# A change to a kernel

A Trainium2 kernel in Tile. Each change is traced through the code before it is run; then its result is given, and at the end why.

## The inputs

From the reference program:

~~~python
D_MODEL = 1024
BATCH = 1
SEQ = 512
DEPTH = 2
DEC_BATCH = 8
DEC_SEQ = 16
PAST_LEN = 256
CHUNK = 64
N_PREV_CHUNKS = 8
WINDOW = N_PREV_CHUNKS * CHUNK
BAND = (N_PREV_CHUNKS + 1) * CHUNK
N_HEADS = 8
HEAD_DIM = 64
ATTN_W = N_HEADS * HEAD_DIM
CONV_W = 512
CONV_K = 3
REL_CLIP = 128
N_REL = 2 * REL_CLIP + 1
D_FF = 2816
EPS = 1e-6
NEG_INF = -1e30
IN_COLS = 3 * CONV_W + 3 * ATTN_W + 2 * D_MODEL
kernel_name = "hybrid_shortconv_chunkband_macaron_step"
_drawn_inputs = setup_inputs
def setup_inputs(seed: int = 0) -> dict:
    key = jax.random.key(seed)
    ks = jax.random.split(key, 24)
    f32 = jnp.float32
    kv_rows = min(WINDOW, PAST_LEN)
    def nrm(k, shape, scale):
        return jax.random.normal(k, shape, f32) * scale
    def gain(k, shape):
        return 1.0 + 0.02 * jax.random.normal(k, shape, f32)
    return {
        "x_prompt": nrm(ks[0], (BATCH, SEQ, D_MODEL), 1.0),
        "x_sample": nrm(ks[1], (DEC_BATCH, DEC_SEQ, D_MODEL), 1.0),
        "cache_k": nrm(ks[2], (DEPTH, DEC_BATCH, kv_rows, N_HEADS, HEAD_DIM), 1.0),
        "cache_v": nrm(ks[3], (DEPTH, DEC_BATCH, kv_rows, N_HEADS, HEAD_DIM), 1.0),
        "state_conv": nrm(ks[4], (DEPTH, DEC_BATCH, CONV_K - 1, CONV_W), 1.0),
        "norm_ffn1": gain(ks[5], (DEPTH, D_MODEL)),
        "w_ffn1_gu": nrm(ks[6], (DEPTH, D_MODEL, 2 * D_FF), D_MODEL ** -0.5),
        "w_ffn1_down": nrm(ks[7], (DEPTH, D_FF, D_MODEL), D_FF ** -0.5),
        "norm_mix": gain(ks[8], (DEPTH, D_MODEL)),
        "w_in": nrm(ks[9], (DEPTH, D_MODEL, IN_COLS), D_MODEL ** -0.5),
        "b_gate": nrm(ks[10], (DEPTH, 2 * D_MODEL), 0.02),
        "w_conv": nrm(ks[11], (DEPTH, CONV_K, CONV_W), CONV_K ** -0.5),
        "rel_bias": nrm(ks[12], (DEPTH, N_HEADS, N_REL), 0.1),
        "w_conv_out": nrm(ks[13], (DEPTH, CONV_W, D_MODEL), CONV_W ** -0.5),
        "w_attn_out": nrm(ks[14], (DEPTH, ATTN_W, D_MODEL), ATTN_W ** -0.5),
        "w_o": nrm(ks[15], (DEPTH, D_MODEL, D_MODEL), D_MODEL ** -0.5),
        "norm_ffn2": gain(ks[16], (DEPTH, D_MODEL)),
        "w_ffn2_gu": nrm(ks[17], (DEPTH, D_MODEL, 2 * D_FF), D_MODEL ** -0.5),
        "w_ffn2_down": nrm(ks[18], (DEPTH, D_FF, D_MODEL), D_FF ** -0.5),
        "norm_final": gain(ks[19], (D_MODEL,)),
    }
def setup_inputs(seed=0):
    import zlib
    import numpy as np
    out = dict(_drawn_inputs(seed))
    spreads = {}
    factors = {'norm_ffn1': 3.304,
     'b_gate': 29.241,
     'rel_bias': 20.466,
     'norm_ffn2': 5.412,
     'norm_final': 8.049}
    for name, (base, spread) in spreads.items():
        noise = np.random.default_rng([zlib.crc32(name.encode()), seed]).standard_normal(out[name].shape)
        drawn = base * np.exp(spread * noise) if base else spread * noise
        out[name] = __import__('jax').numpy.asarray(drawn.astype(out[name].dtype))
    for name, factor in factors.items():
        out[name] = (out[name] * factor).astype(out[name].dtype)
    return out
~~~

## The kernel

This version passes the check below. Parts that the changes do not touch are left out, as marked.

~~~python
from contextlib import ExitStack
import numpy as np
import concourse.bass as bass
import concourse.tile as tile
from concourse import mybir
from concourse._compat import with_exitstack
from concourse.masks import make_identity
F32 = mybir.dt.float32
F32R = mybir.dt.float32r
AF = mybir.ActivationFunctionType
ALU = mybir.AluOpType
PSUM = bass.MemoryType.PSUM
P = 128
HP = P // 2
D = 1024
L = 2
SEQ = 512
NB = 8
TS = 16
T = SEQ + NB * TS
HT = T // 2
# ... lines 22 to 25 left out
CW = 512
FF = 2816
KT = D // P
FT = FF // P
FH = FT // 2
CT = CW // P
CHUNK = 64
CLIP = 128
CH = 1024
EPS = 1e-6
NEG = -1e30
USEG = 2 + TS
NP = KT // 2
# ... lines 39 to 41 left out
FEAT = 2 * P
GROUPS = (T - FEAT) // P
# ... lines 44 to 48 left out
SEVEN = {"co": (4, 5, 6, 7), "ao": (2, 3, 4, 5)}
# ... lines 50 to 58 left out
def chunk_at(name, j):
    at = 0
# ... lines 61 to 64 left out
def by_seven(name, j):
    at, n = chunk_at(name, j)
    return n == 4 and at + n < FT
def ffn_order(name):
    chunks, plain = FFNS[name]
    out, held, j0 = [], [], 0
    for n in chunks:
        ms = list(range(KT)) if held else []
        step = max(2, -(-KT // n))
        for j in range(j0, j0 + n):
            out.append(("std" if j < plain else "gu", j))
            if ms and by_seven(name, held[0]):
                for _ in range((ROWS if n > 2 else (1, 1)).count(j - j0)):
                    out.append(("rows", (ms[:4], held)))
                    ms = ms[4:]
            elif ms:
                out.append(("down", [(m, held) for m in ms[:step]]))
                ms = ms[step:]
        held = list(range(j0, j0 + n))
# ... lines 84 to 87 left out
def mixer_order():
# ... lines 89 to 92 left out
    gates = [mix(("g", m), ("g", m + 1)) for m in range(0, 2 * KT, 2)]
# ... lines 94 to 106 left out
        held = 0
# ... lines 108 to 129 left out
        held = 0
# ... lines 131 to 147 left out
def trunk(ctx: ExitStack, tc: tile.TileContext, xin, wst, small, pbias, samplebias, kcache, vcache, gfin,
          yout, yrows, ko, vo, co):
    nc = tc.nc
    PE, DVE, ACT, POOL, SP = nc.tensor, nc.vector, nc.scalar, nc.gpsimd, nc.sync
# ... lines 152 to 154 left out
    wp = ctx.enter_context(tc.tile_pool(name="wp", bufs=3))
    tp = ctx.enter_context(tc.tile_pool(name="tp", bufs=4))
    sp = ctx.enter_context(tc.tile_pool(name="sp", bufs=2))
    ps = ExitStack()
    banks = {}
    def layout(name, pairs):
        ps.close()
        banks.clear()
        for tag, n in (("acc", 2 * pairs), ("pr", 4 - 4 * pairs), ("att", 4)):
# ... lines 164 to 166 left out
    ORDERED = {mybir.EngineType.PE, mybir.EngineType.DVE, mybir.EngineType.Activation}
    def acc(name):
        return banks["acc"].tile([P, 2, 512], F32, tag="acc", name=name)
# ... lines 170 to 173 left out
    def tmp(name):
        return tp.tile([P, UW], F32, tag="t", name=name)[:, :T]
    def split(hi, lo, src):
        ACT.copy(hi, src)
        DVE.tensor_tensor(out=lo, in0=src, in1=hi.bitcast(F32), op=ALU.subtract)
# ... lines 179 to 187 left out
    inner, at = set(), 0
    for kind, units in stages():
        n = sum(2 if z in ("gu", "mix") else 1 for z in units)
        if kind == "ffn":
            inner.update(range(at + MARGIN[0], at + n - MARGIN[1]))
        at += n
    raws, ready = [], []
    sums, pool, spool = {}, [None], [None]
    lent, lean, at = {}, set(), 0
    for name, (_, units) in zip([f"{k}{l}" for l in range(L) for k in "amb"], stages()):
        ns = []
        for z in units:
            if z == "gu":
                ns.append(at)
            at += 2 if z in ("gu", "mix") else 1
        if name in LEAN:
            lean.update(ns[slice(*LEAN[name])])
    def lend(n):
        z = lent[n] = pool[0].tile([P, 2, HT], F32, tag="cap", name=f"lent{n}", bufs=6).rearrange(
            "p a b -> p (a b)")[:, h1]
        POOL.dma_start(z, wst[n][:, h1])
        POOL.dma_start(z, wst[n + 1][:, h1], accum_op=ALU.add)
    def load(i):
        while len(raws) <= i:
            n = len(raws)
            if n in inner and n % 4 == 3:
                raw = pool[0].tile([P, CH], F32, tag="raw", name=f"raw{n}", bufs=1)
            else:
                raw = wp.tile([P, CH], F32, tag="raw", name=f"raw{n}", bufs=3)
            raws.append(raw)
            SP.dma_start(raw, wst[n])
        return raws[i]
    def add(out, a, b, op=ALU.add):
        DVE.tensor_tensor(out=out, in0=a, in1=b, op=op)
    h1, h2 = slice(0, CH // 2), slice(CH // 2, CH)
    whole = slice(0, CH)
    sources = {}
    def source(i):
        if i >= len(slabs):
            return None
        if i not in sources:
            kind, n, arg = slabs[i]
            ra = load(n)
# ... lines 231 to 236 stand in the diff
                if arg == 1 and kind == "gu":
                    if n + 2 in lean:
                        lend(n + 2)
                    st = sums[n] = pool[0].tile([P, CH], F32, tag="s65", name=f"s65_{n}", bufs=1)
                    add(st[:, h2], rb[:, h1], rb[:, h2])
                    add(st[:, h1], st[:, h2], ra[:, h1])
                    sources[i] = [(st, whole)]
                elif arg == 1:
                    flush()
                    st = sums[n] = spool[0].tile([P, CH // 2], F32, tag="s6", name=f"s6_{n}", bufs=1)
# ... lines 247 to 250 left out
                elif arg == 2:
                    if kind == "gu" and n not in lean:
                        add(ra[:, h1], ra[:, h1], rb[:, h1])
                    add(ra[:, h2], sums.pop(n)[:, h1], ra[:, h2])
                    sources[i] = [(lent.pop(n), h1), (ra, h2)] if n in lean else [(ra, whole)]
# ... lines 256 to 259 left out
    def prep(i):
# ... lines 261 to 264 left out
        hi = wp.tile([P, CH], F32R, tag="whi", name=f"whi{i}", bufs=3)
        lo = wp.tile([P, CH], F32R, tag="wlo", name=f"wlo{i}", bufs=3)
        ready.append((hi, lo))
        o = 0
        for src, c in parts:
            d = slice(o, o + c.stop - c.start)
# ... lines 271 to 273 left out
    def flush():
        for lo, src, hi in pending:
            DVE.tensor_tensor(out=lo, in0=src, in1=hi.bitcast(F32), op=ALU.subtract)
        pending.clear()
# ... lines 278 to 289 left out
    def ahead():
        source(len(ready))
# ... lines 292 to 299 left out
    class Tiles:
        def __init__(self):
            self.cur = None
            self.at = self.n = 0
        def take(self):
            if self.at == self.n:
                self.cur, (kind, _, width) = slab(hold[0])
                assert kind == "plain"
                self.at, self.n = 0, width // P
            j = self.at
            self.at += 1
            return tuple(c[:, j * P : (j + 1) * P] for c in self.cur)
    tiles = Tiles()
    def soon():
        return tc.high_priority(offset=300)
    def seed(ps, m, scale):
        ACT.activation(two(ps), halves(x[m]), AF.Copy, scale=scale)
    def multiply(ps, ws, xs, first, last, seeded=False):
# ... lines 318 to 323 left out
    def steps(ps, ops, at=(), seeded=False):
# ... lines 325 to 330 left out
    def product(ps, ops, at=(), seeded=False):
# ... lines 332 to 359 left out
            raws.append(wp.tile([P, CH], F32, tag="raw", name="raw0", bufs=3))
# ... lines 361 to 363 left out
    def norm(name, goff, ssum, keep):
# ... lines 365 to 381 left out
        st.caps, st.rr = (keep.tile([P, T], F32, name=f"{n}{name}") for n in ("caps", "rr"))
# ... lines 383 to 389 left out
    class Stats:
# ... lines 391 to 398 left out
        def column(self, out, parts, c, start=True, stop=True):
            for i, z in enumerate(parts):
                for o in range(0, P, 32):
                    t = c * P + o
                    if self.halved:
                        t = o // HP * z.shape[1] // 2 + c * HP + o % HP
                    PE.matmul(out[o : o + 32], z[:, t : t + 32], ones[:, 0:1],
                              start=start and i == 0, stop=stop and i == len(parts) - 1)
# ... lines 407 to 415 left out
        def rows(ps, turned):
# ... lines 417 to 425 left out
    def scaled(out, ps, rr):
        DVE.tensor_tensor(out=halves(out), in0=two(ps), in1=halves(rr), op=ALU.mult)
    class Expand(Stats):
# ... lines 429 to 436 left out
        def final(self, m, square=True, late=False):
# ... lines 438 to 452 left out
            B = O[:, 3:5] if odd else E[:, 0:3:2]
# ... lines 454 to 459 left out
            else:
# ... lines 461 to 470 left out
                def rest():
                    ACT.copy(hi[:, 0:3], O[:, 0:3])
                    self.late.append((lo[:, 0:3], O[:, 0:3], hi[:, 0:3]))
                    if end:
                        self.flush()
# ... lines 476 to 494 left out
            hi, lo = (self.fp.tile([P, 7, HT], F32R, name=f"x{i}{n}", tag=f"x{i}{kp}") for i in ("hi", "lo"))
            self.ops.append((hi, lo))
            if kp % 2 == 0:
                self.side = [hp.tile([P, T], F32R, tag=f"h{i}", name=f"x2{i}{n}") for i in ("hi", "lo")]
# ... lines 499 to 505 left out
        def mixed(self, kp):
            n = f"{self.name}_{kp}"
            hi, lo = self.ops[kp]
            (e1, e2), (o1, o2) = ([x[2 * kp + i][:, c] for c in (slice(0, HT), slice(HT, T))] for i in range(2))
            ge, go = (sm[:, self.goff + 2 * kp + i :][:, 0:1] for i in range(2))
            no = less1[:, 2 * kp + 1 : 2 * kp + 2]
            E = self.fp.tile([P, 3, HT], F32, name=f"xe{n}", tag="even", bufs=1)
            def minus(out, a, g, b):
                DVE.scalar_tensor_tensor(out=out, in0=a, scalar=g, in1=b, op0=ALU.mult, op1=ALU.subtract)
            ACT.activation(E[:, 2], e2, AF.Copy, scale=ge)
            minus(E[:, 1], e1, ge, E[:, 2])
            self.flush()
            ACT.copy(hi[:, XT5], E[:, 1])
            self.late.append((lo[:, XT5], E[:, 1], hi[:, XT5]))
            yield
            self.flush()
            O = self.fp.tile([P, 5, HT], F32, name=f"xo{n}", tag="odd", bufs=1)
            minus(O[:, XN6], o2, no, E[:, 1])
            minus(O[:, XT4], o1, no, O[:, XN6])
            minus(O[:, XT7], o2, go, E[:, 2])
            ACT.copy(hi[:, 0:3], O[:, 0:3])
            self.late.append((lo[:, 0:3], O[:, 0:3], hi[:, 0:3]))
            yield
# ... lines 529 to 540 left out
        def square(self, m):
            if m == 0:
                ACT.activation(self.ssum, x[0], AF.Square)
            else:
                self.sq = tmp(f"sq{self.name}_{m}")
                ACT.activation(self.sq, x[m], AF.Square)
        def add(self):
            if self.sq is not None:
                add(self.ssum, self.ssum, self.sq)
            self.sq = None
        def total(self, ps):
            self.sums([self.ssum], ps)
        def root(self):
# ... lines 554 to 561 left out
    def opening(fp, name, goff, n, pairs, tails):
# ... lines 563 to 565 left out
        whi, wlo = (wp.tile([P, CH], F32R, tag=f"w{t}", name=f"w{t}0", bufs=3) for t in ("hi", "lo"))
# ... lines 567 to 575 left out
        mixed = [z for kp in range(NP) for z in [ex.mixed(kp)] * 2]
        made = {2: (0, 1, 2), 3: (3,), 4: (4,), 5: (5, 6), 6: (7,)}
        us, gs, ps = [], [], []
        def out(i):
            j, up = divmod(i, 2)
            if not up:
                gs.append(tmp(f"g{name}_{j}"))
                if j:
                    scaled(gs[j], ps[i], ex.rho)
                    ACT.activation(gs[j], gs[j], AF.Silu)
                else:
                    ACT.copy(halves(gs[j]), two(ps[i]))
                return
            u = tmp(f"u{name}_{j}") if j > 1 else fp.tile([P, T], F32, tag="cap", name=f"u{name}_{j}", bufs=6)
            us.append(u)
            if j:
                scaled(u, ps[i], ex.rho)
                DVE.tensor_tensor(out=u, in0=u, in1=gs[j], op=ALU.mult)
            else:
                ACT.copy(halves(u), two(ps[i]))
# ... lines 596 to 599 left out
        at = {2: {4: begun}, 3: {1: lambda: ex.spread([att(f"nbc{name}_{a}")[:, :HT] for a in range(2)])}}
# ... lines 601 to 637 left out
        ex.rest = None
# ... lines 639 to 676 left out
    held = []
# ... lines 678 to 787 left out
        DVE.tensor_tensor(out=g[:, t1], in0=pa, in1=rho[:, t1], op=ALU.mult)
        ACT.activation(g, g, AF.Silu, scale=-1.0)
# ... lines 790 to 810 left out
    class Pair:
# ... lines 812 to 814 left out
        def product(self, n, u, g, hi, lo, held=None):
            if self.E is None:
# ... lines 817 to 819 left out
                at, kinds = slice(0, 2), (X11, XT5)
            else:
                z = self.O = self.fp.tile([P, 5, HT], F32, name=f"do{n}", tag="odd", bufs=1)
                DVE.tensor_tensor(out=z[:, 3:5], in0=halves(u), in1=halves(g), op=ALU.mult)
                at, kinds = slice(3, 5), (X21, X22)
# ... lines 825 to 839 left out
            hi, lo = (hp.tile([P, T], F32R, tag=f"h{i}", name=f"e{i}{n}") for i in ("hi", "lo"))
# ... lines 841 to 845 left out
        def odd(self, u):
            A, B = self.A, self.B
            hi, lo = (hp.tile([P, T], F32R, tag=f"h{i}", name=f"o{i}{self.name}") for i in ("hi", "lo"))
# ... lines 849 to 854 left out
        def mixed(self):
            hi, lo = (hp.tile([P, T], F32R, tag=f"h{i}", name=f"t{i}{self.name}") for i in ("hi", "lo"))
            ACT.copy(halves(hi), self.B)
            self.low(halves(lo), halves(hi), self.B)
            self.keep((XN6, XT7), hi, lo)
            hi, lo = (self.fp.tile([P, HT], F32R, tag=f"t4{i}{self.i}", name=f"t4{i}{self.name}", bufs=1)
                      for i in ("hi", "lo"))
            ACT.copy(hi, self.A[:, 1])
            self.low(lo, hi, self.A[:, 1])
            self.keep((XT4,), hi, lo)
# ... lines 865 to 870 left out
        def rest(self):
            E, O = self.E, self.O
            for o, a, b in ((XN6, E[:, 1], O[:, 4]), (XT4, O[:, XN6], O[:, 3])):
                DVE.scalar_tensor_tensor(out=O[:, o], in0=a, scalar=-1.0, in1=b,
                                         op0=ALU.mult, op1=ALU.subtract)
            DVE.tensor_tensor(out=O[:, XT7], in0=O[:, 4], in1=E[:, 2], op=ALU.subtract)
            yield
            hi, lo = (hp.tile([P, T], F32R, tag=f"h{i}", name=f"t{i}{self.name}") for i in ("hi", "lo"))
            ACT.copy(halves(hi), O[:, 1:3])
            yield
            self.low(halves(lo), halves(hi), O[:, 1:3])
            self.keep((XN6, XT7), hi, lo)
            yield
            hi, lo = (self.fp.tile([P, HT], F32R, tag=f"t4{i}{self.i}", name=f"t4{i}{self.name}", bufs=1)
                      for i in ("hi", "lo"))
            ACT.copy(hi, O[:, 0])
            yield
            self.low(lo, hi, O[:, 0])
            self.keep((XT4,), hi, lo)
            yield
# ... lines 891 to 895 left out
    def down_rows(fp, n, ms, pairs, tails, later):
        A, B = (acc(f"d{i}{n}") for i in "ab")
# ... lines 898 to 916 left out
        def stage(name, ps, scale=0.5):
# ... lines 918 to 927 left out
        def take(ps, r, cols, scale=0.5):
            for u in range(2):
                xs = x[ms[2 * u + r]][:, cols]
                DVE.scalar_tensor_tensor(out=xs, in0=ps[u], scalar=scale, in1=xs, op0=ALU.mult, op1=ALU.add)
# ... lines 932 to 968 left out
    def ffn(name, fp, ex, goff, after, end=False):
# ... lines 970 to 979 left out
        def seeded_down(name, a, js, nxt):
            for m, _ in a:
                end = m == KT - 1
                pd = acc(f"pd{name}_{js[0]}_{m}") if end else pds.pop(m)
                if m == 0:
                    ws = [[tiles.take() for _ in js] for i in range(2)]
# ... lines 986 to 1017 left out
        for what, a in ffn_order(name):
# ... lines 1019 to 1024 left out
            if what == "gu":
                pair = None
                if by_seven(name, a):
                    i, odd = divmod(a - chunk_at(name, a)[0], 2)
                    if not odd:
                        at = chunk_at(name, a)[0]
                        rows = at and by_seven(name, at - 1)
# ... lines 1032 to 1039 left out
            if what == "rows":
                ms, js = a
# ... lines 1042 to 1056 left out
            for m, js in a:
                if js[0] == last and m < 2 and first_two:
                    if m == 0:
                        two_pd = [acc(f"pd{name}_{js[0]}_{i}") for i in range(2)]
                        ws = [[tiles.take() for _ in js] for i in range(2)]
# ... lines 1062 to 1083 left out
    def mixer(l, after):
        with tc.tile_pool(name=f"yp{l}", bufs=1, reuse_waits="tile") as yp, \
             tc.tile_pool(name=f"op{l}", bufs=1, reuse_waits="tile") as op:
            yas = yp.tile([P, CT, T], F32, name=f"ya{l}")
            h, st, stats = norm(f"m{l}", O_GM + l * KT, yas[:, 0, :], yp)
            rr = st.rr
            ycp = [yp.tile([P, 2, T], F32, name=f"yc{l}_{c}") for c in range(CT // 2)]
            ycs = [z[:, i] for z in ycp for i in range(2)]
            spool[0] = op
            ops = Operands(l, op, h, ycs, [yas[:, c, :] for c in range(1, CT)])
            t1, t2 = slice(0, HT), slice(HT, T)
            cs = st.caps[:, t1], st.caps[:, t2], op.tile([P, HT], F32, name=f"c5{l}")
            gates = {}
            def sigmoid(g, m, scale=1.0):
                bg = O_BG + l * 2 * KT + m
                ACT.activation(g, g, AF.Sigmoid, bias=sm[:, bg : bg + 1], scale=scale)
            layout(f"a{l}", 0)
            with tc.tile_pool(name=f"mp{l}", bufs=2, reuse_waits="tile") as mp:
# ... lines 1102 to 1124 left out
                def gate_pair(m):
                    u, g = gates[m], gates[m + 1] = tmp(f"g{l}_{m}"), tmp(f"g{l}_{m + 1}")
                    def third():
                        DVE.tensor_tensor(out=u, in0=u, in1=rr, op=ALU.mult)
                    return both(f"g{m}", u, g, third, lambda: None)
                def others():
                    DVE.tensor_tensor(out=rr2, in0=rr, in1=rr, op=ALU.mult)
                    for c in range(0, CT, 2):
                        for i in range(c, c + 2):
                            yield from conv(l, i, pair, upper, cs[2], rr2, cn, ycs[i])
                        u, g = tmp(f"b{l}_{c}"), tmp(f"b{l}_{c + 1}")
                        def third():
                            DVE.tensor_tensor(out=u, in0=u, in1=rr, op=ALU.mult)
                            DVE.tensor_tensor(out=ycs[c], in0=ycs[c], in1=u, op=ALU.mult)
                        def last():
                            DVE.tensor_tensor(out=ycs[c + 1], in0=ycs[c + 1], in1=g, op=ALU.mult)
                        yield from both(f"b{c}", u, g, third, last)
                    POOL.dma_start(co[l], cn)
                    yield from gate_pair(0)
                with tc.manual_schedule(engines={mybir.EngineType.PE}):
                    attention(l, h, st, stats, ops, mp, yas, ycp, both, others())
            layout(f"g{l}", 1)
            with tc.tile_pool(name=f"gp{l}", bufs=1, reuse_waits="tile") as gp, \
                 tc.manual_schedule(engines=ORDERED):
                hold[0] = True
                mo = outputs(l, gp, ops.X, st, cs, ycp, yas, sigmoid, gates)
        ex = after()
        with tc.manual_schedule(engines=ORDERED):
            hold[0] = True
            for m in range(KT):
                po = acc(f"po{l}_{m}")
# ... lines 1156 to 1162 left out
    class Operands:
        def __init__(self, l, pool, h, first, second):
            self.l, self.h = l, h
            self.ts = [tuple(pool.tile([P, 3, HT], F32R, name=f"t{i}{l}_{kp}") for i in ("hi", "lo"))
                       for kp in range(NP)]
            self.a = [halves(z) for z in first]
            self.b = [halves(second[kp % len(second)]) for kp in range(NP)]
            t1, t2 = slice(0, HT), slice(HT, T)
# ... lines 1171 to 1177 left out
        def minus(self, out, a, s, b):
            DVE.scalar_tensor_tensor(out=out, in0=a, scalar=s, in1=b, op0=ALU.mult, op1=ALU.subtract)
        def parts(self, hi, lo, z):
            ACT.copy(hi, z)
            DVE.tensor_tensor(out=lo, in0=z, in1=hi.bitcast(F32), op=ALU.subtract)
        def early(self, kp):
            a, b = self.a[kp], self.b[kp]
            ge, _, no = self.gains(kp)
            ACT.activation(b[:, 1], x[2 * kp][:, HT:], AF.Copy, scale=ge)
# ... lines 1187 to 1196 left out
            self.parts(*(z[:, HT:] for z in self.h[2 * kp]), self.a[kp][:, 1])
    def outputs(l, gp, X, st, cs, ycp, yas, sigmoid, gates):
        rr, t1, t2 = st.rr, slice(0, HT), slice(HT, T)
        spare = [gp.tile([P, 2, T], F32, name=f"mm{l}_{i}") for i in range(2)]
        ycs = [z[:, i] for z in ycp for i in range(2)]
        mm = [spare[i // 2][:, i % 2] for i in range(CT)] + ycs
        stage = [halves(st.caps)] + [gp.tile([P, 2, HT], F32, name=f"rs{l}_{i}") for i in range(2)]
# ... lines 1204 to 1218 stand in the diff
            flush()
            block(pa, s1, 0, XN6, every, False, True)
# ... lines 1221 to 1251 stand in the diff
                then()
            g = gates[m]
            if m < KT:
                DVE.tensor_tensor(out=halves(mm[m]), in0=two(py), in1=halves(g), op=ALU.mult)
            else:
                DVE.tensor_tensor(out=halves(g), in0=two(py), in1=halves(g), op=ALU.mult)
                add(mm[m - KT], mm[m - KT], g)
            flush()
        yc, ya, mo = [], [], []
        more = []
        def take(y, name, srcs):
            for c, src in enumerate(srcs):
                y.append(parts(gp, f"y{c}", f"{name}{l}_{c}", src))
        def give(ms):
            for m in ms:
                mo.append(parts(hp, "h", f"m{l}_{m}", mm[m]))
        def mixed(z):
            z = z.rearrange("p c (a b) -> p (c a) b", a=2)
            e1, e2, o1, o2 = (z[:, i] for i in range(4))
            add(e1, e1, e2, ALU.subtract)
# ... lines 1272 to 1282 stand in the diff
            hi, lo = y[2 * i + (k in (X21, X22))]
            return tuple(z[:, t2 if k == X22 else t1] for z in (hi, lo))
        EXTRA = XT5, XT7, XT4, XN6
        def rows(name, y):
            n = f"{name}{l}"
            ms = SEVEN[name]
            gs = [gates[m + (KT if name == "ao" else 0)] for m in ms]
            A, B = (acc(f"r{i}{n}") for i in "ab")
# ... lines 1291 to 1293 left out
            def mul(ps, s, half, k, start):
                for u in range(2):
                    for i in range(2):
                        kp = half * NP + 2 * u + i
                        wh, wl = (z[:, kp * P : (kp + 1) * P] for z in s)
                        xh, xl = kind(y, i, k)
                        for j, (w, x_) in enumerate(((wh, xh), (wh, xl), (wl, xh))):
                            PE.matmul(ps[u], w, x_, start=start and i == 0 and j == 0,
                                      stop=i == 1 and j == 2, skip_group_check=True)
            def gated(r, src, t, scale=None):
                for u in range(2):
                    g = gs[2 * r + u][:, t]
                    out = mm[ms[2 * r + u]][:, t] if name == "co" else g
                    if scale is None:
                        DVE.tensor_tensor(out=out, in0=src[u], in1=g, op=ALU.mult)
# ... lines 1309 to 1321 stand in the diff
            add(s1, two(B), s1)
            w = slab(True)[0]
            flush()
            mul(a, w, 0, XN6, False)
            ACT.copy(s2, two(A))
            gated(0, [s1[:, u] for u in range(2)], t1)
            mul(c, w, 1, XT5, True)
# ... lines 1329 to 1334 left out
            ahead()
            gated(1, [s5[:, u] for u in range(2)], t2, -1.0)
            mul(c, w, 1, X22, False)
            for u in range(2):
                add(s2[:, u], c[u], s2[:, u])
            w = slab(True)[0]
            gated(0, [s2[:, u] for u in range(2)], t2)
# ... lines 1342 to 1365 stand in the diff
        return mo
    def attention(l, h, norms, stats, ops, mp, yas, ycp, both, others):
        rr = norms.rr
        npair = H // 2
        nt = T // P
        NQ = SEQ // P
        KS = PAST + TS
# ... lines 1373 to 1376 left out
        def qk(p):
            q = qa[p] = mp.tile([P, T], F32, name=f"q{l}_{p}", tag="q")
            k = ka[p] = mp.tile([P, T], F32, name=f"k{l}_{p}", tag="k")
            def queries():
                DVE.scalar_tensor_tensor(out=q, in0=q, scalar=HD ** -0.5, in1=rr, op0=ALU.mult, op1=ALU.mult)
                for e in range(2):
                    r = slice(e * HD, (e + 1) * HD)
# ... lines 1384 to 1389 left out
        def work():
            for p in range(1, npair):
                yield from qk(p)
            yield from others
        def fill(n):
            for _ in range(n):
                next(stream, None)
# ... lines 1397 to 1399 left out
        for c in range(KT // 2):
            wh, wl = chunk()
            for kk in range(2):
# ... lines 1403 to 1405 left out
                for t in range(nt):
                    for j, (w, xx) in enumerate(((wh, xh), (wh, xl), (wl, xh))):
                        PE.matmul(pv[t], xx[:, t * P : (t + 1) * P],
# ... lines 1409 to 1412 left out
        for t in (nt - 1, *range(nt - 1)):
            ACT.activation(vs[t], pv[t], AF.Copy, scale=rc[:, t : t + 1])
            POOL.dma_start(vo[l, t], vs[t])
        vnew = vs[NQ]
        for make, kp in ((ops.early, 0), (ops.early, 1), (ops.early, 2), (ops.late, 0), (ops.early, 3),
                         (ops.late, 1), (ops.late, 2), (ops.late, 3)):
            make(kp)
        for i, _ in enumerate(qk(0)):
            if i == 3:
                for kp in range(NP):
                    ops.t5(kp)
# ... lines 1424 to 1426 left out
        def scores(p):
            heads = [2 * p + e for e in range(2)]
            bias, ss, st = [], [], []
            for hh in heads:
                n = f"{l}_{hh}"
                bias.append(mp.tile([P, SEQ], F32, name=f"bias{n}", tag="bias"))
                POOL.dma_start(bias[-1], pbias[l, hh])
                POOL.memset(bias[-1][0:CHUNK, SEQ - CHUNK :], NEG)
                ss.append(mp.tile([P, offs[-1] + SEQ], F32, name=f"s{n}", tag="s") if p % 2
                          else ycp[hh % 2].rearrange("p a t -> p (a t)"))
                st.append(mp.tile([P, 2, NQ], F32, name=f"st{n}", tag="st", bufs=4))
            for rows in ((3,), (1,), (0, 2)):
                pss = [(pr if rows == (1,) else att)(f"pss{l}_{hh}_{rows[0]}") for hh in heads]
                spans, o = [], 0
                for i in rows:
                    spans.append((i, slice(o, o + (i + 1) * P)))
# ... lines 1443 to 1466 left out
        at = {j: sum(width[i] for i in order[:n]) for n, j in enumerate(order)}
        turned = {}
        def turn(p, first=None):
# ... lines 1470 to 1480 left out
            def take(copy, e, js, ps):
                n = sum(width[j] for j in js)
                with soon():
                    copy(pt[e][:, at[js[0]] : at[js[0]] + n], ps[:, :n])
# ... lines 1485 to 1537 left out
        held = {}
        def sscores(b):
# ... lines 1540 to 1548 left out
            rows = slice(b * TS, (b + 1) * TS)
            vn = mp.tile([P, SEQ], F32, name=f"vn{n}", tag="bias")[:, :AW]
# ... lines 1551 to 1618 left out
    def softmax(s, st, parts):
# ... lines 1620 to 1622 left out
        for i, (o, w) in enumerate(parts):
            ACT.activation(s[:, o : o + w], s[:, o : o + w], AF.Exp, bias=st[:, 0, i : i + 1],
                           accum_out=st[:, 1, i : i + 1])
        with soon():
            DVE.reciprocal(st[:, 1, :n], st[:, 1, :n])
    def conv(l, c, pair, upper, c5, rr2, cn, y):
        n = f"{l}_{c}"
        t1, t2 = slice(0, HT), slice(HT, T)
        ct = tmp(f"ct{n}")
# ... lines 1632 to 1634 left out
        first, half = upper(ct)
        def minus(out, a, b):
            DVE.scalar_tensor_tensor(out=out, in0=a, scalar=-1.0, in1=b, op0=ALU.mult, op1=ALU.mult)
        def third(pc):
            half(pc)
# ... lines 1640 to 1643 left out
        o = O_ST + (l * CT + c) * NB * 2
        POOL.tensor_copy(us[:, :, 0:2], sm[:, o : o + NB * 2].rearrange("p (b t) -> p b t", b=NB))
        yield from pair(f"cv{c}", first, lambda pa: add(y[:, t2], pa, c5), third,
# ... lines 1647 to 1649 left out
        wc = [sm[:, O_WC + (l * 3 + j) * CT + c :][:, 0:1] for j in range(3)]
        ACT.activation(y[:, :SEQ], u[:, 0:SEQ], AF.Copy, scale=wc[0])
        ACT.activation(samp(y), us[:, :, 0:TS], AF.Copy, scale=wc[0])
# ... lines 1653 to 1657 left out
    class Final:
        def __init__(self):
            self.st = Stats("f")
            self.ssum = pool[0].tile([P, FEAT], F32, tag="ssum", name="fsum", bufs=1)
            self.acc = sp.tile([P, 2 * GROUPS], F32, tag="facc", name="facc", bufs=1)
            self.root = sp.tile([P, 3 * GROUPS], F32, tag="froot", name="froot", bufs=1)
        def all(self, ops):
            ws = [slab(hold[0])[0] for _ in ops]
            flush()
            layout("e", 0)
            self.g = wp.tile([P, D], F32, tag="raw", name="gfin", bufs=3)
            SP.dma_start(self.g, gfin)
            rr = pool[0].tile([P, T], F32, tag="cap", name="frr", bufs=6)[:, :FEAT]
            st, nb = self.st, FEAT // P
            self.rows = [[pr(f"prow{i}{h}") for h in range(2)] for i in range(2)]
            self.y = [pool[0].tile([P, D], F32, tag="raw", name="yrow0", bufs=1)]
            self.y += [wp.tile([P, D], F32, tag="raw", name=f"yrow{i}", bufs=3) for i in range(1, GROUPS)]
            for m in range(KT):
                self.product(m, ops, ws)
                self.take(m)
                if m == 0:
                    ACT.activation(early, self.ssum[:, 0:1], AF.Sqrt)
            for i in range(2):
                self.turned(i)
            ps = att("npsf")[:, :nb]
            for b in range(nb):
                st.column(ps[:, b : b + 1], (self.ssum, self.sq), b)
            ACT.activation(st.s[:, :nb], ps, AF.Sqrt, bias=epst[:, 0:1], scale=1.0 / D)
# ... lines 1686 to 1705 stand in the diff
                for j, (w, z) in enumerate(((wh, xh), (wh, xl), (wl, xh))):
                    PE.matmul(self.pd, w[:, m * P : (m + 1) * P], z[:, :FEAT], start=k == 0 and j == 0,
                              stop=k == len(ops) - 1 and j == 2)
        def take(self, m):
            xm = x[m][:, :FEAT]
            add(xm, self.pd, xm)
            if m > 1:
                add(self.ssum, self.ssum, self.sq)
            self.sq = self.ssum if m == 0 else tmp(f"sqf{m}")[:, :FEAT]
            ACT.activation(self.sq, xm, AF.Square)
        def turned(self, i):
            c = slice(FEAT + i * P, FEAT + (i + 1) * P)
            for m in range(KT):
                h, o = divmod(m, KT // 2)
                PE.matmul(self.rows[i][h][:, o * P : (o + 1) * P], x[m][:, c], ident, is_transpose=True,
# ... lines 1721 to 1747 stand in the diff
                                     in1=rr, op0=ALU.mult, op1=ALU.mult)
            SP.dma_start(yout[:, k], z)
    fp = ExitStack()
    def open_pool(name):
        pool[0] = fp.enter_context(tc.tile_pool(name=name, bufs=1, reuse_waits="tile"))
    layout("f", 1)
    for l in range(L):
# ... lines 1755 to 1773 left out
def _stream(i):
    def chunks(tiles):
        if not tiles:
            return np.zeros((0, P, CH), np.float32)
        t = np.concatenate([z.reshape(-1, P, P) for z in tiles])
        t = np.concatenate([t, np.zeros((-len(t) % 8, P, P), t.dtype)])
        return t.reshape(-1, 8, P, P).transpose(0, 2, 1, 3).reshape(-1, P, CH)
    out = []
    for l in range(L):
        def ffn(name, gu, down):
# ... lines 1784 to 1786 left out
            for what, a in ffn_order(name):
# ... lines 1788 to 1797 left out
                elif what == "rows":
                    parts.append(chunks(held))
                    held = []
                    ms, js = a
                    parts.append(chunks([d[m][js[0] + o : js[-1] + 1 : 2] for r in range(2)
                                         for o in range(2) for m in ms[r::2]]))
# ... lines 1804 to 1812 left out
        rows = {"q": q, "k": k, "B": _cols(B), "C": _cols(C), "V": _cols(V), "g": _cols(g),
                "co": _cols(i["w_conv_out"][l]), "ao": _cols(i["w_attn_out"][l]), "o": _cols(i["w_o"][l])}
        held = []
        for what, m in mixer_order():
            if what == "v":
                out.append(v.reshape(KT // 2, 2, P, AW).transpose(0, 2, 1, 3).reshape(-1, P, CH))
            elif what == "mix":
                out.append(chunks(held))
                held = []
                out.append(chunks([rows[name][a][o::2] for name, a in m for o in range(2)]))
            elif what == "rows":
                out.append(chunks(held))
                held = []
                name, ms = m
# ... lines 1827 to 1859 left out
def kernel(**inputs):
# ... lines 1861 to 1864 left out
    for name, a in _layout(inputs).items():
        a = np.ascontiguousarray(a)
        arrays[f"in_{name}"] = a
        args.append(nc.dram_tensor(f"in_{name}", a.shape, mybir.dt.from_np(a.dtype), kind="ExternalInput").ap())
    for name, shape in _OUTS.items():
        args.append(nc.dram_tensor(f"out_{name}", shape, F32, kind="ExternalOutput").ap())
# ... lines 1871 to 1889 left out
~~~

## The check

Each version is built for the chip and then run in the instruction-level simulator with its race detector on. The run must end, and the outputs must be finite and agree with the reference within bounds. A version can fail by a data race, a semaphore race, a deadlock, NaN or inf, wrong values, a read of memory that it has not written, or a refusal by the build. The simulator fills memory that was never written with NaN and refuses most reads of bytes that still belong to an earlier tile. Tile gives a tile its slot at its first write; tiles of one tag take their slots in the order in which the code first writes them, while other ready work may be reordered; a deadlock over slots is found when the kernel is built.

## Change 1, to the kernel above

~~~diff
--- before.py
+++ after.py
@@ -231,6 +231,8 @@
             if kind == "plain":
                 sources[i] = [(ra, slice(0, arg))]
             elif arg == 0:
+                if n in lean and n not in lent:
+                    lend(n)
                 sources[i] = [(ra, whole)]
             else:
                 rb = load(n + 1)
@@ -1204,15 +1206,22 @@
         X11, X21, X22, XN6, XT5, XT7, XT4 = (X[i] for i in ("11", "21", "22", "N6", "T5", "T7", "T4"))
         c1, u2, c5 = cs
         every = range(NP)
-        def gate_pair(m, then=None):
+        lates = []
+        def due():
+            for f in lates:
+                f()
+            lates.clear()
+        def gate_pair(m, at):
             n = f"{l}_{m}"
             pa, pb, pc = (att(f"q{i}{n}")[:, :HT] for i in "abc")
             u, g = gates[m], gates[m + 1] = tmp(f"g{n}"), tmp(f"g{n}_1")
             s0 = quiet()
             block(pa, s0, 0, X11, every, True, True)
             ACT.copy(c1, pa)
+            due()
             prep(used[0] + 1)
             flush()
+            at[0]()
             block(pb, s0, 1, X21, every, True, True)
             add(u[:, t1], pb, c1)
             s1 = slab(True)[0]
@@ -1221,31 +1230,32 @@
             ACT.copy(u2, pa)
             block(pc, s1, 1, XT5, every, True, True)
             ACT.copy(c5, pc)
+            at[1]()
             s2 = slab(True)[0]
             block(pa, s2, 0, XT7, every, False, True)
             add(g[:, t2], pa, c5)
             DVE.tensor_tensor(out=g[:, t2], in0=g[:, t2], in1=rr[:, t2], op=ALU.mult)
             flush()
             ahead()
-            if then:
-                then()
+            at[2]()
             block(pc, s2, 1, X22, every, False, True)
             add(u[:, t2], pc, u2)
             s3 = slab(True)[0]
             DVE.tensor_tensor(out=u, in0=u, in1=rr, op=ALU.mult)
-            sigmoid(u, m)
+            lates.append(lambda: sigmoid(u, m))
             if m == 2:
                 for i in range(2):
                     sigmoid(gates[i], i)
             block(pa, s3, 0, XT4, every, False, True)
             DVE.tensor_tensor(out=g[:, t1], in0=pa, in1=rr[:, t1], op=ALU.mult)
-            sigmoid(g, m + 1, -1.0)
+            lates.append(lambda: sigmoid(g, m + 1, -1.0))
             flush()
         def parts(pool, tag, name, src):
             hi, lo = (pool.tile([P, T], F32R, tag=f"{tag}{i}", name=f"{name}{i}") for i in ("hi", "lo"))
             split(hi, lo, src)
             return hi, lo
         def out(m, y, then=None):
+            due()
             py = acc(f"py{l}_{m}")
             product(py, y)
             if then:
@@ -1272,11 +1282,14 @@
             add(e2, o2, e2, ALU.subtract)
             for out, a in ((o2, e1), (o1, o2)):
                 DVE.scalar_tensor_tensor(out=out, in0=a, scalar=-1.0, in1=out, op0=ALU.mult, op1=ALU.subtract)
+            yield
             i = len(more) % 2
             hi, lo = (gp.tile([P, 4, HT], F32R, tag=f"x{i}{p}", name=f"x{p}{l}_{len(more)}") for p in ("hi", "lo"))
             ACT.copy(hi, z)
             more.append((hi, lo))
-            return lambda: DVE.tensor_tensor(out=lo, in0=z, in1=hi.bitcast(F32), op=ALU.subtract)
+            yield
+            DVE.tensor_tensor(out=lo, in0=z, in1=hi.bitcast(F32), op=ALU.subtract)
+            yield
         def kind(y, i, k):
             if k in EXTRA:
                 return tuple(z[:, EXTRA.index(k)] for z in more[i - 2])
@@ -1309,13 +1322,10 @@
                     else:
                         DVE.scalar_tensor_tensor(out=out, in0=src[u], scalar=scale, in1=g,
                                                  op0=ALU.mult, op1=ALU.mult)
-            def total(r):
-                if name == "ao":
-                    for u in range(2):
-                        add(mm[ms[2 * r + u]], mm[ms[2 * r + u]], gs[2 * r + u])
             w = quiet()
             mul(a, w, 0, X11, True)
             ACT.copy(s1, two(A))
+            due()
             prep(used[0] + 1)
             flush()
             mul(b, w, 1, X21, True)
@@ -1342,24 +1352,26 @@
             mul(a, w, 0, XT4, False)
             flush()
             gated(1, a, t1, -1.0)
-            total(0)
-            total(1)
-        lo = []
-        gate_pair(2, lambda: take(yc, "yc", ycs))
-        out(0, yc, lambda: lo.append(mixed(ycp[0])))
-        out(1, yc, lambda: (lo[0](), lo.append(mixed(ycp[1]))))
-        out(2, yc, lambda: lo[1]())
-        out(3, yc)
-        gate_pair(4)
-        gate_pair(6)
+        def total(r):
+            for m in SEVEN["ao"][2 * r : 2 * r + 2]:
+                add(mm[m], mm[m], gates[KT + m])
+        def beside(m, z):
+            z = mixed(z)
+            gate_pair(m, [lambda: next(z)] * 3)
+        none = lambda: None
+        gate_pair(2, [none, none, lambda: take(yc, "yc", ycs)])
+        for m in range(4):
+            out(m, yc)
+        beside(4, ycp[0])
+        beside(6, ycp[1])
         rows("co", yc)
-        gate_pair(8, lambda: take(ya, "ya", [yas[:, c, :] for c in range(CT)]))
-        out(8, ya, lambda: lo.append(mixed(yas[:, 0:2])))
-        out(9, ya, lambda: (lo[2](), lo.append(mixed(yas[:, 2:4]))))
-        gate_pair(10, lambda: lo[3]())
-        gate_pair(12)
+        gate_pair(8, [none, none, lambda: take(ya, "ya", [yas[:, c, :] for c in range(CT)])])
+        out(8, ya)
+        out(9, ya)
+        beside(10, yas[:, 0:2])
+        beside(12, yas[:, 2:4])
         rows("ao", ya)
-        gate_pair(14)
+        gate_pair(14, [lambda: total(0), none, lambda: total(1)])
         out(14, ya, lambda: give(range(3)))
         out(15, ya, lambda: give(range(3, 6)))
         give(range(6, KT))
@@ -1686,20 +1698,41 @@
             DVE.reciprocal(st.r[:, :nb], st.s[:, :nb])
             st.turn(self.ssum, st.r[:, :nb])
             self.half(0, 0, ops, ws)
+            self.ahead(0)
+            self.square(0, 0)
+            self.part(0)
             self.half(0, 1, ops, ws)
+            self.square(0, 1)
             st.spread([att(f"nbcf{i}")[:, : FEAT // 2] for i in range(2)], self.ssum, rr)
             self.rows.append([att(f"prow2{h}") for h in range(2)])
             self.turned(2)
-            for k in range(4):
+            self.out(0, rr)
+            self.inverse(0)
+            self.scaled(0, 1)
+            self.rest(0)
+            for k in range(1, 4):
                 self.out(k, rr)
             self.half(1, 0, ops, ws)
+            self.square(1, 0)
+            self.part(1)
+            self.half(1, 1, ops, ws)
+            self.square(1, 1)
             for k in range(4, 6):
                 self.out(k, rr)
-            self.half(1, 1, ops, ws)
+            self.inverse(1)
+            for h in range(2):
+                self.scaled(1, h)
+            self.half(2, 0, ops, ws)
+            self.square(2, 0)
+            self.ahead(2)
+            self.part(2)
+            self.half(2, 1, ops, ws)
+            self.square(2, 1)
             for k in range(6, KT):
                 self.out(k, rr)
-            for h in range(2):
-                self.half(2, h, ops, ws)
+            self.inverse(2)
+            self.scaled(2, 1, 2)
+            self.rest(2, 2)
         def product(self, m, ops, ws):
             self.pd = att(f"pdf{m}")[:, :FEAT]
             for k, ((xh, xl), (wh, wl)) in enumerate(zip(ops, ws)):
@@ -1721,27 +1754,40 @@
                           start=o == 0, stop=False, skip_group_check=True)
         def half(self, i, h, ops, ws):
             tokens = slice(FEAT + i * P, FEAT + (i + 1) * P)
-            c = slice(h * CH // 2, (h + 1) * CH // 2)
-            ps, y = self.rows[i][h], self.y[i]
+            c = slice(h * D // 2, (h + 1) * D // 2)
             for k, ((xh, xl), (wh, wl)) in enumerate(zip(ops, ws)):
                 for j, (z, w) in enumerate(((xh, wh), (xl, wh), (xh, wl))):
-                    PE.matmul(ps, z[:, tokens], w[:, c], start=False,
+                    PE.matmul(self.rows[i][h], z[:, tokens], w[:, c], start=False,
                               stop=k == len(ops) - 1 and j == 2, skip_group_check=True)
-            s = self.acc[:, 2 * i + h :][:, 0:1]
-            part, root, r = (self.root[:, 3 * i + o :][:, 0:1] for o in range(3))
-            ACT.activation(tmp(f"sqr{i}{h}")[:, : CH // 2], ps, AF.Square, accum_out=s)
-            if h == 0:
-                DVE.tensor_tensor(out=y[:, c], in0=ps, in1=self.g[:, c], op=ALU.mult)
-                DVE.tensor_scalar(out=part, in0=s, scalar1=1.0 / D, scalar2=EPS, op0=ALU.mult, op1=ALU.add)
-                return
-            ACT.activation(root, s, AF.Sqrt, bias=part, scale=1.0 / D)
-            DVE.reciprocal(r, root)
-            DVE.scalar_tensor_tensor(out=y[:, c], in0=ps, scalar=r, in1=self.g[:, c],
-                                     op0=ALU.mult, op1=ALU.mult)
-            SP.dma_start(yrows[i][:, c], y[:, c])
-            c = slice(0, CH // 2)
-            ACT.activation(y[:, c], y[:, c], AF.Copy, scale=r)
-            ACT.dma_start(yrows[i][:, c], y[:, c])
+        def column(self, i, o):
+            return self.root[:, 3 * i + o :][:, 0:1]
+        def square(self, i, h):
+            ACT.activation(tmp(f"sqr{i}{h}")[:, : D // 2], self.rows[i][h], AF.Square,
+                           accum_out=self.acc[:, 2 * i + h :][:, 0:1])
+        def part(self, i):
+            DVE.tensor_scalar(out=self.column(i, 0), in0=self.acc[:, 2 * i :][:, 0:1], scalar1=1.0 / D,
+                              scalar2=EPS, op0=ALU.mult, op1=ALU.add)
+        def inverse(self, i):
+            ACT.activation(self.column(i, 1), self.acc[:, 2 * i + 1 :][:, 0:1], AF.Sqrt,
+                           bias=self.column(i, 0), scale=1.0 / D)
+            DVE.reciprocal(self.column(i, 2), self.column(i, 1))
+        def ahead(self, i):
+            c = slice(0, D // 2)
+            DVE.tensor_tensor(out=self.y[i][:, c], in0=self.rows[i][0], in1=self.g[:, c], op=ALU.mult)
+        def scaled(self, i, h, n=1):
+            w = D // 2 // n
+            for o in range(n):
+                c = slice(h * D // 2 + o * w, h * D // 2 + (o + 1) * w)
+                DVE.scalar_tensor_tensor(out=self.y[i][:, c], in0=self.rows[i][h][:, o * w : (o + 1) * w],
+                                         scalar=self.column(i, 2), in1=self.g[:, c],
+                                         op0=ALU.mult, op1=ALU.mult)
+                SP.dma_start(yrows[i][:, c], self.y[i][:, c])
+        def rest(self, i, n=1):
+            w = D // 2 // n
+            for o in range(n):
+                c = slice(o * w, (o + 1) * w)
+                ACT.activation(self.y[i][:, c], self.y[i][:, c], AF.Copy, scale=self.column(i, 2))
+                (ACT if o == n - 1 and i else SP).dma_start(yrows[i][:, c], self.y[i][:, c])
         def out(self, k, rr):
             z = x[k][:, :FEAT]
             DVE.scalar_tensor_tensor(out=z, in0=z, scalar=sm[:, O_GF + k : O_GF + k + 1],
~~~

### Trace

1. Hunks in order.
- `source`, `arg == 0`: may call `lend(n)` (tag "cap", two POOL DMAs, dict `lent`).
- `gate_pair`: `then` becomes `at`, a list of three callables; its two sigmoids go into `lates`; `due()` runs them.
- `out`: starts with `due()`.
- `mixed`: a generator with three yields (tags x0/x1 hi and lo of `gp`, in place on `ycp` or `yas`).
- `rows`: `due()` after the copy to `s1`; the inner `total` is removed.
- Driver: new `total`, `beside`, `none`; the order of side work changes.
- `Final.all`: a new sequence. `Final.half`: split into `column`, `square`, `part`, `inverse`, `ahead`, `scaled`, `rest` (PSUM `rows`, SBUF `acc`, `root`, `y`, tag "t").

2. Does the new `lend(n)` fire a second time, or take a seventh "cap" tile? The code before did `lent.pop(n)` at `arg == 2` for every gu n in `lean`, and the only filler was `lend(n + 2)` at `arg == 1` of the earlier unit. That version passes, so every lean n it reached had been lent by n-2. With slabs taken by rising index, `arg == 1` of n-2 precedes `arg == 0` of n, so `n not in lent` is false there. The line is inert as LEAN stands; LEAN's own lines are left out and not altered.

3. Do the deferred sigmoids run before any reader of the gate? Each lambda closes over the `u`, `g`, `m` of its own call. By hand:
- gate_pair(2) queues 2 and 3; out(0) starts with `due()`. Gates 0 and 1 are still done directly under `m == 2`.
- gate_pair(4) queues 4 and 5; gate_pair(6) runs them after `ACT.copy(c1, pa)`, then queues 6 and 7. `rows("co")` runs those after `ACT.copy(s1, two(A))`, ahead of the first `gated(0, ...)`.
- gate_pair(8): run by out(8). gate_pair(10): run by 12. gate_pair(12): run by `rows("ao")`.
- gate_pair(14): run by out(14). No sigmoid is left over.
Each is an in-place ACT access to a tile last written on DVE, and Tile tracks that dependency.

4. Tag "t" has four slots (`bufs=4`). Can the longer gate life fill them? At gate_pair(2): 0 to 3 are four. out(0) to out(3) read all. 4 to 7 are four, read in `rows("co")`. 8 and 9 are read by out(8) and out(9). 10 to 13 are four, and these now live past `rows("ao")`, because `total` moved. gate_pair(14) needs two slots. Its first write to a gate is `add(u[:, t1], pb, c1)`, which follows `at[0]()`, that is `total(0)`.
`total(0)` takes SEVEN["ao"][0:2] = 2, 3, so it reads gates 10 and 11 for the last time on DVE. Two slots, the oldest two, are free. `u` takes one; `g`, first written by `add(g[:, t2], pa, c5)`, takes the other. That write comes before `total(1)` in `at[2]`, but it needs only the slot of 11. No cycle forms. Had `total(0)` stood at `at[2]`, this would have locked up.

5. Are the sums complete before `give`? `total(0)` finishes mm[2], mm[3]; `total(1)` mm[4], mm[5]. out(8) and out(9) did mm[0] and mm[1]. The `then` of out(14) gives 0 to 2, that of out(15) gives 3 to 5, and the last `give` takes 6 and 7, which the `add` of out(14) and out(15) completed. Every read has its final write earlier.

6. The generator: three calls of `next(z)` per `beside`, three yields, so no StopIteration and the `lo` line does run. First trip: in-place differences on ycp[0]; second: `hi` copy and `more.append`; third: `lo`. `len(more)` is 0 for beside(4), 1 for beside(6), 2 and 3 later, so tags are x0, x1, x0, x1. `kind` reads `more[i - 2]`, the last two: 0 and 1 at "co", 2 and 3 at "ao". The second use of x0 comes after `rows("co")` has read the first.
Is `ycp` changed before the plain operands are taken? `take(yc, ...)` runs at `at[2]` of gate_pair(2), and out(0..3) read only those copies. mm[4..7] alias `ycs`, but `rows("co")` writes them after both `lo` reads. For `yas`, `take` is at gate_pair(8) and the in-place work at 10 and 12. The order holds.

7. Is the weight order kept for the host stream? gate 2, out 0-3, gates 4 and 6, co, gate 8, out 8 and 9, gates 10 and 12, ao, gate 14, out 14 and 15: the same sequence of `slab` and `product` as before.

8. `Final`: GROUPS = (640 - 256) / 128 = 3; acc has 6 columns, root 9; the highest indices are 5 and 8. Halves written:
- i=0: `ahead` fills 0:512, `scaled(0, 1)` writes 512:1024, `rest(0)` scales 0:512.
- i=1: `scaled` for h=0 and 1, with no `ahead` needed.
- i=2: `ahead(2)`, then `scaled(2, 1, 2)` writes 512:768 and 768:1024, and `rest(2, 2)` covers 0:256 and 256:512.
All 1024 columns of each row group go out once.

9. Statistics before use: `square(i, 0)` writes acc[2i], `part` reads it; `square(i, 1)` writes acc[2i+1], `inverse` reads it with `bias=self.column(i, 0)` and fills column 2; only then `scaled` and `rest`. This holds for i=0 (inverse after out(0)), i=1 and i=2. The accumulator read after a same-engine write is the hazard the Trainium skill's VectorE page warns of; Tile supplies that wait.

10. PSUM: `ahead(0)` on DVE and `square(0, 0)` on ACT both read rows[0][0]. The skill's PSUM page makes even two reads of one bank a collision. They belong to one tensor, and Tile serializes two engines on one bank within a tensor. PE's `half(0, 1)` writes rows[0][1], another tile. `DVE.tensor_tensor` in `ahead` has one PSUM input, `scaled` likewise, so operands are legal.

11. Slots in `Final`: wp "raw" holds gfin, y1, y2. y1 is first written in `scaled(1, 0)`, y2 in `ahead(2)`, later, matching three slots. The "sqr" tiles are 512 wide within 640 and are freed after their single write. PR and att allocations keep their order. The method `ahead` does not shadow the outer function, since class names are not seen by bare lookup, and no attribute shares a method's name.

12. Weighing: no step ended in a fault. The riskiest new access is the delayed read of gates 10 to 13 across gate_pair(14)'s slots; `gate_pair(14, [lambda: total(0), none, lambda: total(1)])` closes it by freeing two slots before the first write. Residual doubt lies in the lines left out of `rows` and `quiet`. The forecast is a pass.

Verdict before the run: it passes the check (chance of passing: 90 in 100).

### Result

The version passed the check.

## Why change 1 passed

A near version deadlocked:

~~~text
DeadlockException: Deadlock detected!
Tile g0_14_8572 (needed by I-8604, InstTensorTensor from kernel.py::221) is waiting for a slot of tag 't' of pool 'tp' (bufs=4); all of that tag's slots are held by g0_10_1_8172, g0_10_8171, g0_12_1_8305, g0_12_8304.
Tile raw115_8695 (needed by I-8696, InstDMACopy from kernel.py::218) is waiting for a slot of tag 'raw' of pool 'wp' (bufs=3); all of that tag's slots are held by raw112_8525, raw113_8637, raw114_8657.
If the tiles on a line above must be live at the same time, raise bufs= for their tag or give some of them another tag.
  line 1917, in kernel: with tile.TileContext(nc) as tc:
~~~

From that version to this one:

~~~diff
--- before.py
+++ after.py
@@ -1372,5 +1372,5 @@
         beside(12, yas[:, 2:4])
         rows("ao", ya)
-        gate_pair(14, [none, lambda: total(0), lambda: total(1)])
+        gate_pair(14, [lambda: total(0), none, lambda: total(1)])
         out(14, ya, lambda: give(range(3)))
         out(15, ya, lambda: give(range(3, 6)))
~~~

The tight place is tag "t" of pool `tp`, which has four slots. Removing `total` from `rows` keeps gates 10 to 13 live after `rows("ao", ya)`, so all four are taken when `gate_pair(14, ...)` begins. Its first write to a gate is `add(u[:, t1], pb, c1)` on DVE.

In the passing version `at[0]()` is `total(0)` and stands above that add. It covers m = 2 and 3, so it reads `gates[10]` and `gates[11]` for the last time and frees two slots: one for `u`, one for `g`.

The near version puts `total(0)` in `at[1]`, below the add. The message names `g0_14_8572`, needed by I-8604, an InstTensorTensor, waiting on slots held by `g0_10_8171`, `g0_10_1_8172`, `g0_12_8304` and `g0_12_1_8305`. Line 221 of the kernel is the `DVE.tensor_tensor` inside the helper `add`, and `g0_14` is `u`, so the instruction is that add. The reads that would free 10 and 11 come later in DVE's ordered stream (`manual_schedule(engines=ORDERED)`), so neither can go. The `raw115_8695` line is likely a consequence; the message does not link the two.

The deciding rule is stated in the check: a tile takes its slot at its first write. With the printed `bufs=4` all taken, enough last reads to free a slot must precede that write on an ordered engine.

On a chip. No chip run of this version is shown, and a pass in the simulator leaves that open.

The trace in hindsight. The forecast was right. Step 4 decided it: it counted gates 10 to 13 as four, found that `at[0]()` precedes the first write of `u`, and saw that two freed slots serve `u` and `g`. The near run's message lists exactly those four holders. Its added remark that `total(0)` at `at[2]` would lock up is not run; the run at `at[1]` shows the same block.



Step 2 rests on LEAN, whose lines are left out, and on the earlier version having passed; steps 3 and 12 lean on `rows`, left out in part, and step 12 names `quiet`, left out whole. The pass settles the open doubt of step 12 about them for the simulator.

To carry over. When the last read of tiles is moved later past the first write of new tiles of the same tag on an engine kept in order, count the live tiles against `bufs` at that first write and check that enough last reads stand above it.
